# A change to a kernel

A Trainium2 kernel in Tile. Each change is traced through the code before it is run; then its result is given, and at the end why.

## The inputs

From the reference program:

~~~python
D_MODEL = 1024
BATCH = 1
SEQ = 1024
DEPTH = 1
PLE_DIM = 256
MLA_HEADS = 8
QK_NOPE = 64
QK_ROPE = 32
V_HEAD = 64
Q_LORA = 384
KV_LORA = 256
ROPE_THETA = 10000.0
Q_BLOCK = 128
SSM_WIDTH = 512
SSM_GROUP = 16
SSM_GROUPS = SSM_WIDTH // SSM_GROUP
SSM_STATE = 64
DT_MIN = 1e-3
DT_MAX = 1e-1
D_FF = 2816
LN_EPS = 1e-5
RMS_EPS = 1e-6
ALPHA = (2.0 * DEPTH) ** 0.25
BETA = (8.0 * DEPTH) ** -0.25
MLA_WIDTH = MLA_HEADS * V_HEAD
SPLIT_POINTS = (Q_LORA,
                Q_LORA + KV_LORA,
                Q_LORA + KV_LORA + QK_ROPE,
                Q_LORA + KV_LORA + QK_ROPE + SSM_WIDTH,
                Q_LORA + KV_LORA + QK_ROPE + SSM_WIDTH + D_MODEL)
IN_COLS = Q_LORA + KV_LORA + QK_ROPE + SSM_WIDTH + 2 * D_MODEL
kernel_name = "hybrid_mla_s5_macaron_deepnorm_encoder"
_first_inputs = setup_inputs
_narrow_inputs = setup_inputs
~~~

The reference program's inputs, by name, type and shape:

~~~text
x: float32 [1, 1024, 1024]
p: float32 [1, 1, 1024, 256]
ffn1_w1: float32 [1, 1024, 2816]
ffn1_w3: float32 [1, 1024, 2816]
ffn1_w2: float32 [1, 2816, 1024]
ln1_g: float32 [1, 1024]
ln1_b: float32 [1, 1024]
w_in: float32 [1, 1024, 3232]
q_norm_g: float32 [1, 384]
kv_norm_g: float32 [1, 256]
w_uq: float32 [1, 384, 8, 96]
w_uk: float32 [1, 256, 8, 64]
w_uv: float32 [1, 256, 8, 64]
w_o_attn: float32 [1, 512, 1024]
ssm_lam_re_f: float32 [1, 32, 64]
ssm_lam_im_f: float32 [1, 32, 64]
ssm_log_dt_f: float32 [1, 32]
ssm_b_re_f: float32 [1, 32, 64, 16]
ssm_b_im_f: float32 [1, 32, 64, 16]
ssm_c_re_f: float32 [1, 32, 16, 64]
ssm_c_im_f: float32 [1, 32, 16, 64]
ssm_lam_re_b: float32 [1, 32, 64]
ssm_lam_im_b: float32 [1, 32, 64]
ssm_log_dt_b: float32 [1, 32]
ssm_b_re_b: float32 [1, 32, 64, 16]
ssm_b_im_b: float32 [1, 32, 64, 16]
ssm_c_re_b: float32 [1, 32, 16, 64]
ssm_c_im_b: float32 [1, 32, 16, 64]
ssm_d: float32 [1, 32, 16]
w_glu: float32 [1, 512, 512]
w_o_ssm: float32 [1, 512, 1024]
w_out: float32 [1, 1024, 1024]
ln2_g: float32 [1, 1024]
ln2_b: float32 [1, 1024]
ffn2_w1: float32 [1, 1024, 2816]
ffn2_w3: float32 [1, 1024, 2816]
ffn2_w2: float32 [1, 2816, 1024]
ln3_g: float32 [1, 1024]
ln3_b: float32 [1, 1024]
ple_w_proj: float32 [1, 256, 1024]
ple_w_gate: float32 [1, 1024, 1024]
ln4_g: float32 [1, 1024]
ln4_b: float32 [1, 1024]
~~~

## The kernel

This version passes the check below. Parts that the changes do not touch are left out, as marked.

~~~python
from contextlib import ExitStack
from itertools import chain
import concourse.bass as bass
from concourse import mybir
from concourse.masks import make_identity
from concourse._compat import with_exitstack
F32 = mybir.dt.float32
F32R = mybir.dt.float32r
BF16 = mybir.dt.bfloat16
I32 = mybir.dt.int32
AF = mybir.ActivationFunctionType
ALU = mybir.AluOpType
AX = mybir.AxisListType
PSUM = bass.MemoryType.PSUM
DRAM = bass.MemoryType.DRAM
ALPHA = 2.0 ** 0.25
LN_EPS = 1e-5
RMS_EPS = 1e-6
D = 1024
NF = 22
# ... lines 21 to 28 stand in the diff
    enter = ctx.enter_context
    V, S, G, PE = nc.vector, nc.scalar, nc.gpsimd, nc.tensor
    cst = enter(tc.tile_pool(name="cst", bufs=1))
    wts = enter(tc.tile_pool(name="wts", bufs=3))
    xts = enter(tc.tile_pool(name="xts", bufs=4))
    sml = enter(tc.tile_pool(name="sml", bufs=4))
    dram = enter(tc.tile_pool(name="dram", bufs=1, space=DRAM))
    pup = enter(tc.tile_pool(name="pup", bufs=2, space=PSUM))
    pdn = enter(tc.tile_pool(name="pdn", bufs=4, space=PSUM))
    idt = cst.tile([128, 128], F32, name="idt")
    make_identity(nc, idt)
    def split(src, hi, lo):
        S.activation(hi, src, AF.Copy)
        V.tensor_tensor(out=lo, in0=src, in1=hi.bitcast(F32), op=ALU.subtract)
    def load_raw(src, n=1024):
        raw = wts.tile([128, n], F32, tag="raw", bufs=RAW, name="raw")
        nc.sync.dma_start(raw, src)
        return raw
    def wload(src, tag="u", pool=None, bufs=None, n=1024):
        pool = pool or wts
        raw = load_raw(src, n)
        hi = pool.tile([128, n], F32R, tag=tag + "h", bufs=bufs, name="whi")
        lo = pool.tile([128, n], F32R, tag=tag + "l", bufs=bufs, name="wlo")
        split(raw, hi, lo)
        return hi, lo
    def mm3(out, pairs):
        n, last = 0, 3 * len(pairs) - 1
        for (ah, al), (bh, bl) in pairs:
            for a, b in ((ah, bh), (ah, bl), (al, bh)):
                PE.matmul(out, lhsT=a, rhs=b, start=(n == 0), stop=(n == last))
                n += 1
    def xtiles():
        hi = [xts.tile([128, 8, 512], F32R, tag="x", name="xhi") for _ in range(2)]
        lo = [xts.tile([128, 8, 512], F32R, tag="x", name="xlo") for _ in range(2)]
        return hi, lo
    def up(ps, w, xT, h):
        wh, wl = w
        mm3(ps, [((wh[:, k * 128:k * 128 + 128], wl[:, k * 128:k * 128 + 128]),
                  (xT[0][h][:, k, :], xT[1][h][:, k, :])) for k in range(8)])
    def up_pair(ps, ws, xT, h):
        for k in range(8):
            ks = slice(k * 128, k * 128 + 128)
            for p, (wh, wl) in zip(ps, ws):
# ... lines 72 to 83 stand in the diff
                        op0=ALU.add, op1=ALU.mult)
        scratch = pool.tile([128, 1024], BF16, tag="s", bufs=2, name="scr")
        S.activation(scratch, a, AF.Square, bias=nm, accum_out=sq)
        V.tensor_scalar(out=v, in0=sq, scalar1=1.0 / D, scalar2=LN_EPS, op0=ALU.mult, op1=ALU.add)
        S.activation(sq, v, AF.Sqrt)
        V.reciprocal(y, sq)
        V.tensor_tensor(out=sq, in0=y, in1=y, op=ALU.mult)
        V.tensor_tensor(out=sq, in0=sq, in1=v, op=ALU.mult)
        V.tensor_scalar(out=sq, in0=sq, scalar1=-0.5, scalar2=1.5, op0=ALU.mult, op1=ALU.add)
        V.tensor_tensor(out=rs, in0=y, in1=sq, op=ALU.mult)
        if out is not None:
            cs = [slice(c, c + 512) for c in (0, 512)]
            for c in cs:
                V.scalar_tensor_tensor(out=a[:, c], in0=a[:, c], scalar=nm, in1=gt[:, c], op0=ALU.add, op1=ALU.mult)
            for c in cs:
                V.scalar_tensor_tensor(out=a[:, c], in0=a[:, c], scalar=rs, in1=bt[:, c], op0=ALU.mult, op1=ALU.add)
                nc.sync.dma_start(out[:, c], a[:, c])
            return
        V.tensor_tensor(out=nm, in0=nm, in1=rs, op=ALU.mult)
        S.activation(a, a, AF.Identity, bias=nm, scale=rs)
        G.tensor_tensor(out=a, in0=a, in1=gt, op=ALU.mult)
        V.tensor_tensor(out=a, in0=a, in1=bt, op=ALU.add)
    def transpose_in(a, j, xT, late):
        hi, lo = xT
        h, c = divmod(j, 4)
        cs = slice(c * 128, c * 128 + 128)
        n = 4 if late else 8
        for k0 in range(0, 8, n):
            t = (pdn if late else pup).tile([128, n * 128], F32, tag="dn" if late else "up", name="tln")
# ... lines 113 to 123 stand in the diff
            while ready:
                bring(True)
        for j, sums in steps:
            layer_norm(acc[j], sums, gt, bt, pool)
            ready.append(j)
            if len(ready) > lag:
                bring(False)
# ... lines 131 to 137 stand in the diff
                mm3(p, [((h[0][:, js], h[1][:, js]), (w[0][:, ns], w[1][:, ns]))
                        for h, w in zip(hs, ws)])
                a = acc[j][:, ns]
                if first or last:
                    V.scalar_tensor_tensor(out=a, in0=a, scalar=ALPHA if first else 1.0, in1=p,
                                           op0=ALU.mult, op1=ALU.add,
                                           accum_out=sums[:, n:n + 1] if last else None)
# ... lines 145 to 181 stand in the diff
    gbd = dram.tile([8, 128, 1024], F32, name="gbd")
    mbd = dram.tile([8, 128, 1024], F32, name="mbd")
    latd = dram.tile([6, 128, 1024], F32, name="latd")
    rmsd = dram.tile([2, 128, 1024], F32, name="rmsd")
    ud = dram.tile([4, 128, 1024], F32, name="ud")
    zd = dram.tile([4, 128, 1024], F32, name="zd")
    def half(state, h):
        for w, p in zip(*state):
            up(p[:, h * 512:h * 512 + 512], w, x1T, h)
    def begin(jobs):
        state = ([wload(A[src][m]) for src, m, _, _ in jobs],
                 [pup.tile([128, 1024], F32, tag="up", name="pg") for _ in jobs])
        half(state, 0)
        return state
    def project(ev, jobs, state=None):
        state = state or begin(jobs)
        half(state, 1)
        for (_, m, func, dst), p in zip(jobs, state[1]):
            o = ev.tile([128, 1024], F32, tag="ev", bufs=2, name="og")
            S.activation(o, p, func)
            nc.sync.dma_start(dst[m], o)
        return o
# ... lines 204 to 244 stand in the diff
    def latents(ev, tp):
        ones = tp.tile([128, 128], F32R, name="ones")
        G.memset(ones.bitcast(F32), 1.0)
        def t(tag, dt=F32):
            return tp.tile([128, 512], dt, tag=tag, name="r" + tag)
        for i, (m0, n) in enumerate(((0, 3), (3, 2))):
            tot = [t("t0"), t("t1")]
            for m in range(m0, m0 + n):
                o = project(ev, [("w_lat", m, AF.Copy, latd)])
                for h in range(2):
                    sq = tot[h] if m == m0 else t(f"t{2 + h}")
                    S.activation(sq, o[:, h * 512:h * 512 + 512], AF.Square)
# ... lines 257 to 261 left out
                p = pdn.tile([128, 512], F32, tag="dn", name="pms")
# ... lines 263 to 275 left out
    def attention(ap, ssm_out, second):
        Ps, qs, vts, pts, wq = {}, {}, {}, {}, []
        ap.tile([128, 1024], F32, tag="P", bufs=3, name="P0")
# ... lines 279 to 284 left out
        G.tensor_tensor(out=kr, in0=kr, in1=tab, op=ALU.mult)
# ... lines 286 to 291 left out
        def values(hd):
            w = wload(A["w_uv"][hd // 4], n=512)
            vt = bp.tile([128, 8, 512], F32R, tag="vt", bufs=1, name="vt")
            for j in range(8):
                p = pdn.tile([128, 512], F32, tag="dn", name="pv")
                js = slice(j * 128, j * 128 + 128)
# ... lines 298 to 303 left out
        def keys(pr):
            w = wload(A["w_uk"][pr], n=256)
            for h in range(2):
                sl = slice(h * 512, h * 512 + 512)
                p = pdn.tile([128, 512], F32, tag="dn", name="pk")
# ... lines 309 to 313 left out
        def queries(hd, h):
            e = hd % 2
            R = (even, odd)[e]
            if h == 0:
                wq[:] = wload(A["w_uq"][hd], n=384)
                qs[hd] = [ap.tile([128, 1024], F32R, tag=t, bufs=2, name=t) for t in ("qh", "ql")]
# ... lines 320 to 322 left out
            sl = slice(h * 512, h * 512 + 512)
            qh, ql = (q[:, sl] for q in qs[hd])
            p = pdn.tile([128, 512], F32, tag="dn", name="pq")
# ... lines 326 to 335 left out
        def weights(i):
            hd, n = divmod(i, 8)
# ... lines 338 to 340 left out
            cs = slice(n * 128, n * 128 + 128)
            p = pup.tile([128, 1024], F32, tag="up", name="ps")
            for h in range(2):
                sl = slice(h * 512, h * 512 + 512)
                mm3(p[:, sl], [((qh[r, cs], ql[r, cs]), (kh[r, sl], kl[r, sl]))])
            mx = sml.tile([128, 1], F32, tag="mx", name="mx")
            sm = sml.tile([128, 1], F32, tag="sm", name="sm")
            V.reduce_max(mx, p, axis=AX.X)
            V.tensor_scalar(out=mx, in0=mx, scalar1=-SCALE, scalar2=None, op0=ALU.mult)
            P = ap.tile([128, 1024], F32, tag="P", bufs=3, name="P")
            S.activation(P, p, AF.Exp, bias=mx, scale=SCALE, accum_out=sm)
            V.reciprocal(sm, sm)
            G.tensor_scalar(out=P, in0=P, scalar1=sm, scalar2=1.0, op0=ALU.mult, op1=ALU.mult)
            Ps[i] = P
# ... lines 355 to 363 stand in the diff
                tp = pdn.tile([128, 512], F32, tag="dn", name="tpp")
                for k in range(4):
                    PE.transpose(tp[:, k * 128:k * 128 + 128],
                                 P[:, (q * 4 + k) * 128:(q * 4 + k) * 128 + 128], idt)
                h, l = pts[i // 2][q]
                split(tp.rearrange("p (k n) -> p k n", k=4), h[:, :, cs], l[:, :, cs])
        def mix(i):
            hd, n = divmod(i, 4)
            pr, e = divmod(hd, 2)
            vt, pt = vts[hd // 4], pts.pop(i)
            p = pdn.tile([128, 512], F32, tag="dn", name="pov")
            c0 = (pr % 2) * 256 + e * 128
# ... lines 376 to 383 left out
            cs = slice(n * 256, n * 256 + 256)
            S.activation(Oh[r, pr, cs], o[r], AF.Copy)
            G.tensor_tensor(out=Ol[r, pr, cs], in0=o[r], in1=Oh[r, pr, cs].bitcast(F32), op=ALU.subtract)
        def ahead(i):
            hd, n = divmod(i, 8)
# ... lines 389 to 404 left out
        bp = second()
# ... lines 406 to 422 left out
    aside, left = ExitStack(), ExitStack()
    pool = lambda stack, name, **kw: stack.enter_context(
        tc.tile_pool(name=name, bufs=1, reuse_waits="tile", **kw))
    sp = pool(left, "s5")
    s5p = pool(left, "s5p")
    step = s5_branch(tc, A, ud, zd, sp, s5p, dram, pdn, idt)
# ... lines 429 to 435 left out
        for _ in range(1 if t in (0, 7) else 2):
            project(sp, [gates.pop(0)])
    last = next(step)
# ... lines 439 to 451 left out
    sh, sl_ = [shp.tile([128, 4, 1024], F32R, name=n) for n in ("sh", "sl")]
    with tc.tile_pool(name="s5z", bufs=1, reuse_waits="tile") as zp:
# ... lines 454 to 456 left out
        wg = [wload(A["w_glu"][i]) for i in range(2)]
# ... lines 458 to 469 left out
        for m in range(4):
            w = wg[m // 2]
            p = pup.tile([128, 1024], F32, tag="up", name="pglu")
            for h in range(2):
                cs = slice(h * 512, h * 512 + 512)
# ... lines 475 to 490 left out
    gt = []
    def ssm_out(ms):
        for mm in ms:
            w = wload(A["w_o_ssm"][mm])
            for m in (2 * mm, 2 * mm + 1):
                if m % 4 == 0:
                    gt[:] = [xts.tile([128, 4, 1024], F32, tag="x", name="gb")]
                    for i in range(4):
                        nc.sync.dma_start(gt[0][:, i, :], gbd[m + i])
                o = gt[0][:, m % 4, :]
                p = pup.tile([128, 1024], F32, tag="up", name="pyb")
                for h in range(2):
                    sl = slice(h * 512, h * 512 + 512)
                    mm3(p[:, sl], [(wk, (sh[:, k, sl], sl_[:, k, sl])) for k, wk in enumerate(slab4(w, m % 2))])
                    V.tensor_tensor(out=o[:, sl], in0=o[:, sl], in1=p[:, sl], op=ALU.mult)
                nc.sync.dma_start(mbd[m], o)
    mp = pool(left, "mla")
    def second():
        shs.close()
        return pool(aside, "mlb", side="right")
# ... lines 511 to 521 stand in the diff
            if m % 4 == 0:
                mg[:] = [xts.tile([128, 4, 1024], F32, tag="x", name="mg") for _ in range(2)]
                for t, src in zip(mg, (mbd, gad)):
                    for i in range(4):
                        nc.sync.dma_start(t[:, i, :], src[m + i])
            mb, ga = [t[:, m % 4, :] for t in mg]
            hh = fp.tile([128, 1024], F32R, tag="hh", bufs=HB, name="mh")
            hl = fp.tile([128, 1024], F32R, tag="hl", bufs=HB, name="ml")
            hs.append((hh, hl))
            p = pup.tile([128, 1024], F32, tag="up", name="pya")
            for h in range(2):
                sl = slice(h * 512, h * 512 + 512)
                mm3(p[:, sl], [(wk, (Oh[:, k, sl], Ol[:, k, sl])) for k, wk in enumerate(slab4(w, m % 2))])
# ... lines 535 to 537 left out
                split(t, hh[:, sl], hl[:, sl])
        def mix():
            todo = None
            for c0, c1 in ((0, 2), (2, 5), (5, 8)):
                hs, ws = [], []
                for m in range(c0, c1):
                    if m % 2 == 0:
                        w = wload(A["w_o_attn"][m // 2])
                    merge(m, w, hs, ws)
                if todo:
                    for step in down(acc, *todo, c0 == 2, False):
                        pass
                todo = hs, ws
# ... lines 551 to 597 stand in the diff
    V, S, G, PE = nc.vector, nc.scalar, nc.gpsimd, nc.tensor
    MUL, ADD, SUB = ALU.mult, ALU.add, ALU.subtract
    def tile(shape, tag, bufs=1, dt=F32):
        return pool.tile([128] + shape, dt, tag=tag, bufs=bufs, name=tag)
    def load(name, shape):
        t = tile(shape, name)
        nc.sync.dma_start(t, A[name])
        return t
    slots, room = {}, []
    def t32(name):
        if name not in slots:
            if not room:
                t = tile([16, 32], ("t2", "t3", "Xr")[len(slots) // 16])
# ... lines 611 to 615 left out
    def ts(out, a, s1, op0, s2=None, op1=None, eng=G):
# ... lines 617 to 625 left out
        G.tensor_scalar(out=w, in0=a, scalar1=s, scalar2=None, op0=op0)
        G.tensor_tensor(out=out, in0=w, in1=b, op=op1)
# ... lines 628 to 635 left out
        ts(q, z, 1.4426950408889634, MUL, MAGIC, ADD, eng=V)
        ts(q, q, MAGIC, SUB, eng=V)
# ... lines 638 to 640 left out
        ts(p, p, 1.0, ADD, eng=V)
        ts(q, q, 127.0, ADD, 0.0, ALU.max, eng=V)
        ts(q, q, 8388608.0, MUL, eng=V)
# ... lines 644 to 650 left out
    def sincos(sn, cs, x):
# ... lines 652 to 657 left out
        s0, c0, b0, h0 = t32("s0"), t32("c0"), t32("b0"), t32("h0")
# ... lines 659 to 662 left out
        ts(c0, p2, 1.0, ADD, eng=V)
# ... lines 664 to 692 left out
    dt, mag, sn, cs = t32("dt"), t32("mag"), t32("sn"), t32("cs")
# ... lines 694 to 737 left out
    for i, src in enumerate((Pr, Pi)):
# ... lines 739 to 771 left out
    def gen(t):
# ... lines 773 to 781 left out
        V.tensor_scalar(out=Vi, in0=Vi, scalar1=-1.0, scalar2=None, op0=MUL)
# ... lines 783 to 786 left out
            ps = pdn.tile([128, 512], F32, tag="dn", name="pw")
# ... lines 788 to 793 left out
        for src, o in zip((br, bi), bd):
# ... lines 795 to 797 left out
        pk = pdn.tile([128, 512], F32, tag="dn", name="pkx")
# ... lines 799 to 807 left out
        V.scalar_tensor_tensor(out=K[0:64, c], in0=eye[0:64, :], scalar=dsk[0:64, t:t + 1], in1=K[0:64, c],
                               op0=MUL, op1=ADD)
        nc.sync.dma_start(kd[t], K[0:64, :])
        M = tile([4, 128], "M", 2)
# ... lines 812 to 818 left out
    def scan(t, ops):
# ... lines 820 to 822 left out
            e = pdn.tile([128, 512], F32, tag="dn", name="pe")
# ... lines 824 to 830 left out
        t1, t2, t3, t4 = [tile([4, 128], f"t{i}") for i in range(4)]
# ... lines 832 to 840 left out
        X = x1, x3 = tile([4, 128], "Xr"), tile([4, 128], "Xi")
# ... lines 842 to 853 left out
    def read_out(t, ops, X):
        Vf, _, M, _ = ops
        yp = pdn.tile([128, 512], F32, tag="dn", name="py")
        for g in range(4):
            o = yp[:, g * 128:g * 128 + 128]
            PE.matmul(o, lhsT=M[:, g, :], rhs=U[:, 4 * t + g, :], start=True, stop=False)
            for i in range(2):
                last = PE.matmul(o, lhsT=Vf[i][:, g, :], rhs=X[i][:, g, :], start=False, stop=(i == 1))
# ... lines 862 to 875 left out
    for t in range(8):
        X = scan(t, ops)
        nxt = gen(t + 1) if t < 7 else None
        yield
        last = read_out(t, ops, X)
        ops = nxt
    yield last
def pack(inputs):
# ... lines 884 to 886 left out
    def slab(w):
        k, m = w.shape
        return w.reshape(k // 128, 128, m // 128, 128).transpose(2, 1, 0, 3).reshape(m // 128, 128, k)
    def slab2(w):
        t = slab(w)
        m, _, k = t.shape
        return t.reshape(m // 2, 2, 128, k).transpose(0, 2, 1, 3).reshape(m // 2, 128, 2 * k)
    def rows2(w):
        k, n = w.shape
        return w.reshape(k // 256, 2, 128, n).transpose(0, 2, 1, 3).reshape(k // 256, 128, 2 * n)
    x = a["x"][0]
    out["x"] = x
    out["xT"] = x.reshape(128, 2, 4, 8, 128).transpose(1, 4, 3, 2, 0).reshape(2, 128, 8, 512)
# ... lines 900 to 906 stand in the diff
    kr = w[:, 640:672]
    ks = np.concatenate([kr[:, 16:], kr[:, :16]], 1)
    out["w_lat"] = slab(np.concatenate([w[:, :640], ks, kr, kr, ks], 1))
    out["w_u"] = slab(w[:, 672:1184])
    out["w_ga"], out["w_gb"] = slab(w[:, 1184:2208]), slab(w[:, 2208:3232])
    out["norm_g"] = np.concatenate([a["q_norm_g"][0], a["kv_norm_g"][0]]).reshape(5, 128).T
    uq = a["w_uq"][0]
    cols = []
    for h in range(HEADS):
        n, r = uq[:, h, :64], uq[:, h, 64:]
        s = np.concatenate([r[:, 16:], r[:, :16]], 1)
        cols += [n, r, s] if h % 2 == 0 else [s, r, n]
# ... lines 919 to 964 left out
~~~

## The check

Each version is built for the chip and then run in the instruction-level simulator with its race detector on. The run must end, and the outputs must be finite and agree with the reference within bounds. A version can fail by a data race, a semaphore race, a deadlock, NaN or inf, wrong values, a read of memory that it has not written, or a refusal by the build. The simulator fills memory that was never written with NaN and refuses most reads of bytes that still belong to an earlier tile. Tile gives a tile its slot at its first write; tiles of one tag take their slots in the order in which the code first writes them, while other ready work may be reordered; a deadlock over slots is found when the kernel is built.

## Change 1, to the kernel above

~~~diff
--- before.py
+++ after.py
@@ -21,8 +21,10 @@
 HEADS = 8
 SCALE = 96.0 ** -0.5
 CH = 3
-HB = 4
+HB = 3
 RAW = 4
+NP = NF // 2
+DUOS = [(p, min(2, NP - p)) for p in range(0, NP, 2)]
 @with_exitstack
 def layer_kernel(ctx, tc, A):
     nc = tc.nc
@@ -72,12 +74,10 @@
                 for i, (a, b) in enumerate(((wh, xT[0]), (wh, xT[1]), (wl, xT[0]))):
                     PE.matmul(p, lhsT=a[:, ks], rhs=b[h][:, k, :],
                               start=(k == 0 and i == 0), stop=(k == 7 and i == 2))
-    def ln_params(g, b):
-        gt = cst.tile([128, D], F32, tag="lng", name="lng")
-        bt = cst.tile([128, D], F32, tag="lnb", name="lnb")
-        nc.sync.dma_start(gt, g.to_broadcast([128, D]))
-        nc.sync.dma_start(bt, b.to_broadcast([128, D]))
-        return gt, bt
+    def ln_params(t, g, b):
+        for i, src in enumerate((g, b)):
+            nc.sync.dma_start(t[:, i, :], src.to_broadcast([128, D]))
+        return t[:, 0, :], t[:, 1, :]
     def layer_norm(a, sums, gt, bt, pool, out=None):
         nm, sq, v, y, rs = [sml.tile([128, 1], F32, tag=f"ln{i}", name=f"ln{i}") for i in range(5)]
         V.tensor_scalar(out=nm, in0=sums[:, 0:1], scalar1=sums[:, 1:2], scalar2=-1.0 / D,
@@ -113,11 +113,50 @@
             for k in range(n):
                 PE.transpose(t[:, k * 128:k * 128 + 128], a[:, (k0 + k) * 128:(k0 + k) * 128 + 128], idt)
             split(t.rearrange("p (k n) -> p k n", k=n), hi[h][:, k0:k0 + n, cs], lo[h][:, k0:k0 + n, cs])
-    def norm_in(steps, acc, gt, bt, xT, pool, done=None, lag=3):
+    def blocks_of(xa, tb, tc_, td):
+        a, b = slice(0, 4), slice(4, 8)
+        return {1: [t[:, a, :] for t in xa], 2: [t[:, b, :] for t in xa],
+                6: [t[:, a, :] for t in tb], 5: [t[:, b, :] for t in tb],
+                7: [t[:, a, :] for t in tc_], 3: [t[:, b, :] for t in tc_],
+                4: [td[:, a, :], td[:, b, :]]}
+    def transpose_sums(a, j, X, pool):
+        (xa, tb, tc_, td), c = X, j % 4
+        cs = slice(c * 128, c * 128 + 128)
+        def turned(src):
+            t = pup.tile([128, 1024], F32, tag="up", name="tln")
+            for k in range(8):
+                PE.transpose(t[:, k * 128:k * 128 + 128], src[:, k * 128:k * 128 + 128], idt)
+            return t
+        def k8(t):
+            return t.rearrange("p (k n) -> p k n", n=128)
+        if j < 4:
+            t = turned(a[j])
+            split(k8(t), xa[0][:, :, cs], xa[1][:, :, cs])
+            return
+        l, r = slice(0, 512), slice(512, 1024)
+        t1 = turned(a[j - 4])
+        pool = pool[0]
+        o = pool.tile([128, 1024], F32, tag="v", bufs=4, name="xo")
+        S.activation(o, t1, AF.Copy)
+        t2 = turned(a[j])
+        p = pool.tile([128, 1024], F32, tag="v", bufs=4, name="xp")
+        V.tensor_tensor(out=p[:, r], in0=t2[:, l], in1=o[:, l], op=ALU.subtract)
+        V.tensor_tensor(out=p[:, l], in0=t2[:, r], in1=p[:, r], op=ALU.subtract)
+        split(k8(p), tb[0][:, :, cs], tb[1][:, :, cs])
+        q = pool.tile([128, 1024], F32, tag="v", bufs=4, name="xq")
+        S.activation(q[:, r], t2[:, r], AF.Copy)
+        V.tensor_tensor(out=q[:, l], in0=q[:, r], in1=t2[:, l], op=ALU.subtract)
+        G.tensor_tensor(out=o[:, l], in0=o[:, r], in1=p[:, l], op=ALU.subtract)
+        split(k8(q), tc_[0][:, :, cs], tc_[1][:, :, cs])
+        split(k8(o[:, l]), td[:, 0:4, cs], td[:, 4:8, cs])
+    def norm_in(steps, acc, gt, bt, xT, pool, done=None, lag=3, sums_in=None):
         ready = []
         def bring(late):
             j = ready.pop(0)
-            transpose_in(acc[j], j, xT, late)
+            if sums_in:
+                transpose_sums(acc, j, xT, sums_in)
+            else:
+                transpose_in(acc[j], j, xT, late)
             if done:
                 done(j)
         def finish():
@@ -131,7 +170,7 @@
         return finish
     def down(acc, hs, ws, first, last):
         for j in range(8):
-            sums = sml.tile([128, 2], F32, tag="sums", name="sums")
+            sums = sml.tile([128, 2], F32, tag="sums", bufs=8, name="sums")
             for n in range(2):
                 js, ns = slice(j * 128, j * 128 + 128), slice(n * 512, n * 512 + 512)
                 p = pdn.tile([128, 512], F32, tag="dn", name="pd")
@@ -145,37 +184,160 @@
                 else:
                     V.tensor_tensor(out=a, in0=a, in1=p, op=ALU.add)
             yield j, sums
-    def ffn(fp, acc, xT, w1, w3, w2, lead=None, between=None, after_first=None):
-        cuts = [0, 1] + list(range(1 + CH, NF + 1, CH))
-        for c0, c1 in zip(cuts, cuts[1:]):
-            hs, ws = [], []
-            for m in range(c0, c1):
-                a, b = lead() if m == 0 and lead else (wload(w1[m]), wload(w3[m]))
-                ws.append(wload(w2[m], "d", fp, CH))
-                pa = pup.tile([128, 1024], F32, tag="up", name="pa")
-                pb = pup.tile([128, 1024], F32, tag="up", name="pb")
-                hh = fp.tile([128, 1024], F32R, tag="hh", bufs=HB, name="hh")
-                hl = fp.tile([128, 1024], F32R, tag="hl", bufs=HB, name="hl")
-                hs.append((hh, hl))
-                for h in range(2):
-                    sl = slice(h * 512, h * 512 + 512)
-                    if m == 0 and lead:
-                        up_pair((pa[:, sl], pb[:, sl]), (a, b), xT, h)
-                    else:
-                        up(pa[:, sl], a, xT, h)
-                        up(pb[:, sl], b, xT, h)
-                    if m == 0 and h == 0 and between:
-                        between()
-                    s = fp.tile([128, 512], F32, tag="s", bufs=2, name="s")
-                    S.activation(s, pa[:, sl], AF.Silu)
-                    V.scalar_tensor_tensor(out=s, in0=s, scalar=0.5, in1=pb[:, sl],
-                                           op0=ALU.mult, op1=ALU.mult)
-                    split(s, hh[:, sl], hl[:, sl])
-            if c0 == 0 and after_first:
-                after_first()
-            for step in down(acc, hs, ws, c0 == 0, c1 == NF):
-                if c1 == NF:
-                    yield step
+    def prod(out, a, b, first):
+        n = 0
+        for k in range(4):
+            ks = slice(k * 128, k * 128 + 128)
+            for x, y in ((a[0], b[0]), (a[0], b[1]), (a[1], b[0])):
+                PE.matmul(out, lhsT=x[:, ks], rhs=y[:, k, :], start=(first and n == 0), stop=(n == 11),
+                          skip_group_check=True)
+                n += 1
+    def slabs_in(src, p):
+        return load_raw(src[p]), load_raw(src[p + NP])
+    def sums_of(fp, r1, r2, hl=None):
+        l, r = slice(0, 512), slice(512, 1024)
+        if hl is None:
+            hl = [wts.tile([128, 1024], F32R, tag=t, name=n) for t, n in (("uh", "whi"), ("ul", "wlo"))]
+            split(r1, *hl)
+        c = fp.tile([128, 1024], F32, tag="v", bufs=4, name="c")
+        V.tensor_tensor(out=c[:, r], in0=r2[:, l], in1=r2[:, r], op=ALU.add)
+        V.tensor_tensor(out=c[:, l], in0=c[:, r], in1=r1[:, l], op=ALU.subtract)
+        sh, sl = [wts.tile([128, 1024], F32R, tag=t, name=n) for t, n in (("uh", "shi"), ("ul", "slo"))]
+        split(c, sh, sl)
+        V.tensor_tensor(out=r2[:, l], in0=r1[:, l], in1=r2[:, l], op=ALU.subtract)
+        th, tl = [fp.tile([128, 1024], F32R, tag="v", bufs=4, name=n) for n in ("thi", "tlo")]
+        split(r2, th, tl)
+        V.tensor_tensor(out=r1[:, l], in0=r1[:, r], in1=c[:, l], op=ALU.subtract)
+        f = fp.tile([128, 1024], F32R, tag="v", bufs=4, name="fhl")
+        split(r1[:, l], f[:, l], f[:, r])
+        return {1: (hl[0][:, l], hl[1][:, l]), 2: (hl[0][:, r], hl[1][:, r]),
+                6: (sh[:, l], sl[:, l]), 5: (sh[:, r], sl[:, r]),
+                7: (th[:, l], tl[:, l]), 4: (th[:, r], tl[:, r]), 3: (f[:, l], f[:, r])}
+    def ffn_up(fp, X, w1, w3, hd, lead):
+        l, r = slice(0, 512), slice(512, 1024)
+        def big(name):
+            return fp.tile([128, 1024], F32, tag="a", bufs=8, name=name)
+        def product(A, B, left, right, d21, begun=None):
+            xy, z = begun or start(A, B)
+            x, y = xy[:, l], xy[:, r]
+            S.activation(left[:, l], x, AF.Copy)
+            prod(x, A[6], B[6], False)
+            V.tensor_tensor(out=left[:, l], in0=left[:, l], in1=z, op=ALU.add)
+            S.activation(left[:, r], x, AF.Copy)
+            prod(y, A[5], B[5], True)
+            S.activation(right[:, r], y, AF.Copy)
+            prod(x, A[7], B[7], False)
+            V.tensor_tensor(out=right[:, r], in0=right[:, r], in1=x, op=ALU.add)
+            prod(y, A[3], B[3], False)
+            V.tensor_tensor(out=left[:, r], in0=left[:, r], in1=y, op=ALU.add)
+            prod(x, A[4], B[4], False)
+            d21(x)
+        def banks():
+            return (pup.tile([128, 1024], F32, tag="up", name="pxy"),
+                    pdn.tile([128, 512], F32, tag="dn", name="pz"))
+        def start(A, B):
+            xy, z = banks()
+            prod(xy[:, l], A[1], B[1], True)
+            prod(z, A[2], B[2], True)
+            return xy, z
+        for p in range(NP):
+            begun = None, None
+            if p == 0:
+                rest, begun = lead(banks, start)
+                A1 = rest[0]()
+            else:
+                A1 = sums_of(fp, *slabs_in(w1, p))
+            s1, s2 = big("s1"), big("s2")
+            product(A1, X, s1, s2, lambda x: S.activation(s2[:, l], x, AF.Silu), begun[0])
+            S.activation(s1, s1, AF.Silu)
+            S.activation(s2[:, r], s2[:, r], AF.Silu)
+            A3 = rest[1]() if p == 0 else sums_of(fp, *slabs_in(w3, p))
+            e1, e2 = big("e1"), big("e2")
+            def times(x):
+                V.scalar_tensor_tensor(out=s2[:, l], in0=s2[:, l], scalar=0.5, in1=x, op0=ALU.mult, op1=ALU.mult)
+            product(A3, X, e1, e2, times, begun[1])
+            V.scalar_tensor_tensor(out=s1, in0=s1, scalar=0.5, in1=e1, op0=ALU.mult, op1=ALU.mult)
+            V.scalar_tensor_tensor(out=s2[:, r], in0=s2[:, r], scalar=0.5, in1=e2[:, r],
+                                   op0=ALU.mult, op1=ALU.mult)
+            c1, c2 = big("c1"), big("c2")
+            G.tensor_tensor(out=c1[:, l], in0=s1[:, r], in1=s2[:, r], op=ALU.add)
+            G.tensor_tensor(out=c1[:, r], in0=c1[:, l], in1=s1[:, l], op=ALU.subtract)
+            G.tensor_tensor(out=c2[:, l], in0=s1[:, l], in1=s1[:, r], op=ALU.subtract)
+            G.tensor_tensor(out=c2[:, r], in0=s2[:, l], in1=c1[:, r], op=ALU.subtract)
+            for i, t in ((1, s1[:, l]), (2, s2[:, l]), (4, s2[:, r]), (5, c1[:, l]), (6, c1[:, r]),
+                         (7, c2[:, l]), (3, c2[:, r])):
+                nc.sync.dma_start(hd[i - 1][p // 2][:, p % 2, :], t)
+    def ffn_down(fp, acc, hd, w2, homes):
+        W, ends = {}, {}
+        sums = [sml.tile([128, 2], F32, tag="sums", bufs=8, name="sums") for _ in range(8)]
+        def block(i, q):
+            p, n = DUOS[q]
+            t, o = (W[i], p) if p < 8 else (ends[i[0]], 3 * i[1] + p - 8)
+            return t[:, o:o + n, :]
+        def fetch(i):
+            if i[0] not in ends:
+                ends[i[0]] = homes["end", i[0]]("w2e", F32)
+            W[i] = homes[i]("w2w", F32)
+            for q in range(len(DUOS)):
+                p, n = DUOS[q]
+                nc.sync.dma_start(block(i, q), w2[i[0], i[1]][:, p:p + n, :])
+        X = [pdn.tile([128, 512], F32, tag="dn", name="pd") for _ in range(4)]
+        yt = []
+        count = {}
+        def add(out, j, n, ps, first, last):
+            a = acc[j][:, n * 512:n * 512 + 512]
+            if first or last:
+                V.scalar_tensor_tensor(out=a, in0=a, scalar=ALPHA if first else 1.0, in1=ps, op0=ALU.mult, op1=ALU.add,
+                                       accum_out=sums[j][:, n:n + 1] if last else None)
+            else:
+                V.tensor_tensor(out=a, in0=a, in1=ps, op=ALU.add)
+        b11, b12, b21, b22 = (0, 0), (0, 1), (1, 0), (1, 1)
+        stages = ((1, 0, True, [(0, 0, True, False)]), (5, 1, True, [(4, 1, True, False)]),
+                  (6, 0, False, [(0, 1, True, False)]), (3, 1, False, [(0, 1, False, True)]),
+                  (7, 0, False, [(4, 1, False, True)]), (2, 1, True, [(0, 0, False, True)]),
+                  (4, 0, False, [(4, 0, True, True)]))
+        want = {1: b11, 5: b12, 6: b22, 2: b21}
+        right = {1: b11, 5: b11, 6: b11, 3: b22, 7: b12, 2: b21, 4: b11}
+        less = {5: (b12, b11), 6: (b22, b11), 7: (b22, b12), 4: (b21, b11)}
+        for i, bank, fresh, reads in stages:
+            if i in want:
+                fetch(want[i])
+            if bank == 1 and fresh:
+                yy = [pup.tile([128, 1024], F32, tag="up", name="pdy") for _ in range(2)]
+                Y = [t[:, c:c + 512] for t in yy for c in (0, 512)]
+            P = Y if bank else X
+            held = []
+            for q, (p, n) in enumerate(DUOS):
+                h = load_raw(hd[i - 1][q].rearrange("p a b -> p (a b)")[:, 0:n * 512], n * 512)
+                w = block(right[i], q)
+                if i in less:
+                    x, y = (block(b, q) for b in less[i])
+                    V.tensor_tensor(out=w, in0=x, in1=y, op=ALU.subtract)
+                hh, hl = [wts.tile([128, 1024], F32R, tag=t, name=o) for t, o in (("uh", "hh"), ("ul", "hl"))]
+                wh, wl = [fp.tile([128, 1024], F32R, tag="v", bufs=4, name=o) for o in ("wh", "wl")]
+                split(h[:, 0:n * 512], hh[:, 0:n * 512], hl[:, 0:n * 512])
+                split(w, *[t[:, 0:n * 512].rearrange("p (a b) -> p a b", a=n) for t in (wh, wl)])
+                held.append((p, n, hh, hl, wh, wl))
+                if i == 4 and q == 4:
+                    continue
+                def part(t, first_p=held[0][0]):
+                    for p, n, hh, hl, wh, wl in held:
+                        for a in range(n):
+                            ts = slice(a * 512 + t * 128, a * 512 + t * 128 + 128)
+                            ws = slice(a * 512, a * 512 + 512)
+                            for m, (x, y) in enumerate(((hh, wh), (hh, wl), (hl, wh))):
+                                PE.matmul(P[t], lhsT=x[:, ts], rhs=y[:, ws], start=(fresh and p + a == 0 and m == 0),
+                                          stop=(p + a == NP - 1 and m == 2), skip_group_check=True)
+                for t in range(4):
+                    part(t)
+                    if q == len(DUOS) - 1:
+                        for j, nn, first, last in reads:
+                            add(None, j + t, nn, P[t], first, last)
+                        if i == 4:
+                            yield 4 + t, sums[4 + t]
+                held = []
+                if i == 4 and q < 4:
+                    yield q, sums[q]
     def tok(t):
         return t.rearrange("(p j) d -> j p d", j=8)
     gad = dram.tile([8, 128, 1024], F32, name="gad")
@@ -204,41 +366,85 @@
     gates = ([("w_gb", m, AF.Sigmoid, gbd) for m in range(8)]
              + [("w_ga", m, AF.Sigmoid, gad) for m in range(8)])
     x1d = dram.tile([8, 128, 1024], F32, name="x1d")
+    def xx(name, dt=F32R, shape=(128, 8, 512)):
+        return xts.tile(list(shape), dt, tag="x", name=name)
+    hd = dram.tile([7, 6, 128, 2, 512], F32, name="hd")
     with tc.tile_pool(name="f1", bufs=1, reuse_waits="tile") as fp:
-        acc = [fp.tile([128, 1024], F32, tag="acc", bufs=8, name="acc") for _ in range(8)]
-        xT = xtiles()
-        def lead():
+        def fx(name, dt=F32R, shape=(128, 8, 512)):
+            return fp.tile(list(shape), dt, tag="x", bufs=3, name=name)
+        xa, tb, tcs = [[f(n + e) for e in "hl"] for f, n in ((fx, "xa"), (xx, "tb"), (xx, "tc"))]
+        td = fx("td")
+        def lead(banks, start):
             ws = []
             for name in ("ffn1_w1", "ffn1_w3"):
-                raw = wts.tile([128, 1024], F32, tag="raw", bufs=RAW, name="raw")
+                raw = load_raw_tile()
                 hl = [wts.tile([128, 1024], F32R, tag=t, name=n) for t, n in (("uh", "whi"), ("ul", "wlo"))]
                 ws.append((raw, hl, A[name][0]))
             def part(c):
                 for raw, (hi, lo), src in ws:
                     nc.sync.dma_start(raw[:, c], src[:, c])
                     split(raw[:, c], hi[:, c], lo[:, c])
-            for h in range(2):
-                for k in range(8):
-                    if h == 0 and k == 0:
-                        part(slice(0, 256))
-                    if h == 0 and k == 2:
-                        part(slice(256, 1024))
-                    if k % 2 == 0:
-                        raw = fp.tile([128, 2, 512], F32, tag=("hh", "hl")[k // 2 % 2], bufs=HB, name="rawx")
-                    nc.sync.dma_start(raw[:, k % 2], A["xT"][h, :, k, :])
-                    split(raw[:, k % 2], xT[0][h][:, k, :], xT[1][h][:, k, :])
-            return [w[1] for w in ws]
-        ln = []
-        def load_acc():
-            for j in range(8):
-                nc.sync.dma_start(acc[j], tok(A["x"])[j])
-            ln.extend(ln_params(A["ln1_g"], A["ln1_b"]))
+            raws = [[None] * 4, [None] * 4]
+            def bring(h, kp):
+                raw = raws[h][kp] = fp.tile([128, 2, 512], F32, tag="a", bufs=8, name="rawx")
+                for i in range(2):
+                    nc.sync.dma_start(raw[:, i], A["xT"][h, :, 2 * kp + i, :])
+                return raw
+            part(slice(0, 256))
+            for kp in range(4):
+                raw = bring(0, kp)
+                for i in range(2):
+                    k = 2 * kp + i
+                    split(raw[:, i], xa[0][:, k, :], xa[1][:, k, :])
+                if kp == 0:
+                    part(slice(256, 1024))
+            B = blocks_of(xa, tb, tcs, td)
+            bk = [banks() for _ in range(2)]
+            for i, (x, y) in ((1, (0, 512)), (2, (512, 1024))):
+                n = 0
+                for k in range(4):
+                    ks = slice(x + k * 128, x + k * 128 + 128)
+                    for (xy, z), (_, (wh, wl), _) in zip(bk, ws):
+                        o = xy[:, 0:512] if i == 1 else z
+                        for m, (u, v) in enumerate(((wh, 0), (wh, 1), (wl, 0))):
+                            PE.matmul(o, lhsT=u[:, ks], rhs=B[i][v][:, k, :], start=(k == 0 and m == 0),
+                                      stop=(k == 3 and m == 2), skip_group_check=True)
+            for kp in range(2):
+                bring(1, kp), bring(1, kp + 2)
+            r2 = [load_raw(A[n][NP]) for n in ("ffn1_w1", "ffn1_w3")]
+            t2s = []
+            for kp in range(2):
+                k = 2 * kp
+                t1, b21, b12, b22 = raws[0][kp], raws[0][kp + 2], raws[1][kp], raws[1][kp + 2]
+                V.tensor_tensor(out=t1, in0=b12, in1=t1, op=ALU.subtract)
+                t2 = fp.tile([128, 2, 512], F32, tag="v", bufs=4, name="t2")
+                V.tensor_tensor(out=t2, in0=b22, in1=t1, op=ALU.subtract)
+                split(t2, tb[0][:, k:k + 2, :], tb[1][:, k:k + 2, :])
+                t2s.append(t2)
+            for kp in range(2):
+                k = 2 * kp
+                t1, b21, b12, b22 = raws[0][kp], raws[0][kp + 2], raws[1][kp], raws[1][kp + 2]
+                split(t1, tb[0][:, k + 4:k + 6, :], tb[1][:, k + 4:k + 6, :])
+                G.tensor_tensor(out=b12, in0=b22, in1=b12, op=ALU.subtract)
+                G.tensor_tensor(out=b21, in0=b21, in1=t2s[kp], op=ALU.subtract)
+                split(b12, tcs[0][:, k:k + 2, :], tcs[1][:, k:k + 2, :])
+                split(b22, tcs[0][:, k + 4:k + 6, :], tcs[1][:, k + 4:k + 6, :])
+                split(b21, td[:, k:k + 2, :], td[:, k + 4:k + 6, :])
+            return [lambda i=i: sums_of(fp, ws[i][0], r2[i], ws[i][1]) for i in range(2)], bk
+        def load_raw_tile():
+            return wts.tile([128, 1024], F32, tag="raw", bufs=RAW, name="raw")
+        ffn_up(fp, blocks_of(xa, tb, tcs, td), A["ffn1_w1"], A["ffn1_w3"], hd, lead)
+        acc = [fp.tile([128, 1024], F32, tag="a", bufs=8, name="acc") for _ in range(8)]
+        homes = {(0, 0): fx, ("end", 0): fx, (0, 1): xx, (1, 1): xx, ("end", 1): xx, (1, 0): xx}
+        dn = ffn_down(fp, acc, hd, A["ffn1_w2"], homes)
+        for j in range(8):
+            nc.sync.dma_start(acc[j], tok(A["x"])[j])
         def spill(j):
             nc.sync.dma_start(x1d[j], acc[j])
-        steps = ffn(fp, acc, xT, A["ffn1_w1"], A["ffn1_w3"], A["ffn1_w2"], lead, None, load_acc)
-        first = next(steps)
+        first = next(dn)
+        ln = ln_params(fx("ln", F32, (128, 2, 1024)), A["ln1_g"], A["ln1_b"])
         x1T = xtiles()
-        finish = norm_in(chain([first], steps), acc, *ln, x1T, fp, spill)
+        finish = norm_in(chain([first], dn), acc, *ln, x1T, fp, spill)
         us = [("w_u", m, AF.Copy, ud) for m in range(4)]
         state = begin(us[:2])
         finish()
@@ -355,9 +561,8 @@
         def turn(i):
             P = Ps.pop(i)
             if i % 2 == 0:
-                where = [("pt0", "pt1"), ("lng", "lnb")][i % 4 // 2], ("pt0", "pt1")
-                pts[i // 2] = [[(bp if tag[0] == "p" else cst).tile([128, 4, 256], F32R, tag=tag, name="pt",
-                                                                    bufs=2 if tag[0] == "p" else 1)
+                where = [("pt0", "pt1"), ("ps0", "ps1")][i % 4 // 2], ("pt0", "pt1")
+                pts[i // 2] = [[bp.tile([128, 4, 256], F32R, tag=tag, name="pt", bufs=2 if tag[1] == "t" else 1)
                                 for tag in tags] for tags in where]
             cs = slice((i % 2) * 128, (i % 2) * 128 + 128)
             for q in range(2):
@@ -511,11 +716,13 @@
     Oh, Ol = attention(mp, ssm_out, second)
     left.close()
     aside.close()
+    x2d = dram.tile([8, 128, 1024], F32, name="x2d")
+    fa = enter(tc.tile_pool(name="fa", bufs=1, reuse_waits="tile"))
     with tc.tile_pool(name="f2", bufs=1, reuse_waits="tile") as fp:
-        acc = [fp.tile([128, 1024], F32, tag="acc", bufs=8, name="acc") for _ in range(8)]
+        acc = [fa.tile([128, 1024], F32, tag="a", bufs=8, name="acc") for _ in range(8)]
         for j in range(8):
             nc.sync.dma_start(acc[j], x1d[j])
-        gt, bt = ln_params(A["ln2_g"], A["ln2_b"])
+        gt, bt = ln_params(fp.tile([128, 2, 1024], F32, name="ln"), A["ln2_g"], A["ln2_b"])
         mg = []
         def merge(m, w, hs, ws):
             ws.append(wload(A["w_out"][m], "d", fp, CH))
@@ -551,47 +758,86 @@
             yield from down(acc, *todo, False, True)
         steps = mix()
         first = next(steps)
-        x2T = xtiles()
-        finish = norm_in(chain([first], steps), acc, gt, bt, x2T, fp)
-        gt, bt = ln_params(A["ln3_g"], A["ln3_b"])
-        steps = ffn(fp, acc, x2T, A["ffn2_w1"], A["ffn2_w3"], A["ffn2_w2"], None, finish)
-        first = next(steps)
-        x3T = xtiles()
-        finish = norm_in(chain([first], steps), acc, gt, bt, x3T, fp, lag=1)
-        gt, bt = ln_params(A["ln4_g"], A["ln4_b"])
-        pT = [wload(A["pT"][k], "h", fp, HB) for k in range(2)]
-        sums4 = []
-        for n in range(2):
-            ns = slice(n * 512, n * 512 + 512)
-            wg = [wload(A["ple_w_gate"][n, i], "d", fp, CH) if i > 2 else wload(A["ple_w_gate"][n, i])
-                  for i in range(4)]
-            wp = wload(A["ple_w_proj"][n], "d", fp, CH)
-            for j in range(8):
-                if n == 0 and j == 4:
-                    finish()
-                h, c = divmod(j, 4)
-                cs, js = slice(c * 128, c * 128 + 128), slice(j * 128, j * 128 + 128)
-                p = pdn.tile([128, 512], F32, tag="dn", name="pgate")
-                mm3(p, [((x3T[0][h][:, k, cs], x3T[1][h][:, k, cs]),
-                         tuple(w[:, (k % 2) * 512:(k % 2) * 512 + 512] for w in wg[k // 2]))
-                        for k in range(8)])
-                q = pdn.tile([128, 512], F32, tag="dn", name="pproj")
-                mm3(q, [((pT[k][0][:, js], pT[k][1][:, js]),
-                         tuple(w[:, k * 512:k * 512 + 512] for w in wp)) for k in range(2)])
-                s = fp.tile([128, 512], F32, tag="s", bufs=2, name="gs")
-                S.activation(s, p, AF.Sigmoid)
-                V.tensor_tensor(out=s, in0=s, in1=q, op=ALU.mult)
-                if n == 0:
-                    sums4.append(sml.tile([128, 2], F32, tag="sums4", bufs=8, name="sums4"))
-                V.scalar_tensor_tensor(out=acc[j][:, ns], in0=acc[j][:, ns], scalar=ALPHA, in1=s,
-                                       op0=ALU.mult, op1=ALU.add, accum_out=sums4[j][:, n:n + 1])
-                if n == 1:
-                    out = tok(A["out"])[j]
-                    if j > 5:
-                        layer_norm(acc[j], sums4[j], gt, bt, fp, out)
-                    else:
-                        layer_norm(acc[j], sums4[j], gt, bt, fp)
-                        nc.sync.dma_start(out, acc[j])
+        xa, tb = [[xx(n + e) for e in "hl"] for n in ("xa", "tb")]
+        X2, late = [xa, tb, None, None], [None]
+        def store(j):
+            nc.sync.dma_start(x2d[j], acc[j])
+        finish = norm_in(chain([first], steps), acc, gt, bt, X2, fp, store, 4, late)
+    fb = enter(tc.tile_pool(name="fb", bufs=1, reuse_waits="tile"))
+    class Both:
+        def tile(self, *args, **kw):
+            return (fa if kw.get("tag") == "a" else fb).tile(*args, **kw)
+    def x16(name, dt=F32R, shape=(128, 8, 512)):
+        return fb.tile(list(shape), dt, tag="x", bufs=3, name=name)
+    fp = Both()
+    late[0] = fp
+    X2[2:] = [[x16("tch"), x16("tcl")], x16("td")]
+    def lead2(banks, start):
+        rs = [slabs_in(A["ffn2_" + n], 0) for n in ("w1", "w3")]
+        hls, begun = [], []
+        for r1, _ in rs:
+            hl = [wts.tile([128, 1024], F32R, tag=t, name=n) for t, n in (("uh", "whi"), ("ul", "wlo"))]
+            split(r1, *hl)
+            hls.append(hl)
+            l, r = slice(0, 512), slice(512, 1024)
+            begun.append(start({1: [t[:, l] for t in hl], 2: [t[:, r] for t in hl]}, blocks_of(*X2)))
+        finish()
+        return [lambda i=i: sums_of(fp, *rs[i], hls[i]) for i in range(2)], begun
+    ffn_up(fp, blocks_of(*X2), A["ffn2_w1"], A["ffn2_w3"], hd, lead2)
+    acc = [fa.tile([128, 1024], F32, tag="a", bufs=8, name="acc") for _ in range(8)]
+    dn = ffn_down(fp, acc, hd, A["ffn2_w2"], {(0, 0): xx, ("end", 0): xx, (0, 1): xx, (1, 1): xx,
+                                               ("end", 1): x16, (1, 0): x16})
+    for j in range(8):
+        nc.sync.dma_start(acc[j], x2d[j])
+    first = next(dn)
+    gt, bt = ln_params(x16("ln", F32, (128, 2, 1024)), A["ln3_g"], A["ln3_b"])
+    x3T = [[f(n) for _ in range(2)] for f, n in ((xx, "xhi"), (x16, "xlo"))]
+    finish = norm_in(chain([first], dn), acc, gt, bt, x3T, fp, lag=2)
+    gt, bt = ln_params(x16("ln", F32, (128, 2, 1024)), A["ln4_g"], A["ln4_b"])
+    pq = xx("pq", F32R, (128, 4, 1024))
+    pT = []
+    for k in range(2):
+        split(load_raw(A["pT"][k]), pq[:, 2 * k, :], pq[:, 2 * k + 1, :])
+        pT.append((pq[:, 2 * k, :], pq[:, 2 * k + 1, :]))
+    sums4 = []
+    wq = xx("wq", F32R, (128, 4, 1024))
+    for n in range(2):
+        ns = slice(n * 512, n * 512 + 512)
+        def extra(i, src):
+            if n == 0:
+                hl = [fp.tile([128, 1024], F32R, tag="v", bufs=4, name=m) for m in ("whi", "wlo")]
+            else:
+                hl = [wq[:, 2 * i + e, :] for e in range(2)]
+            split(load_raw(src), *hl)
+            return hl
+        wg = [extra(0, A["ple_w_gate"][n, i]) if i > 2 else wload(A["ple_w_gate"][n, i]) for i in range(4)]
+        wp = extra(1, A["ple_w_proj"][n])
+        for j in range(8):
+            if n == 0 and j == 4:
+                finish()
+            h, c = divmod(j, 4)
+            cs, js = slice(c * 128, c * 128 + 128), slice(j * 128, j * 128 + 128)
+            p = pdn.tile([128, 512], F32, tag="dn", name="pgate")
+            mm3(p, [((x3T[0][h][:, k, cs], x3T[1][h][:, k, cs]),
+                     tuple(w[:, (k % 2) * 512:(k % 2) * 512 + 512] for w in wg[k // 2]))
+                    for k in range(8)])
+            q = pdn.tile([128, 512], F32, tag="dn", name="pproj")
+            mm3(q, [((pT[k][0][:, js], pT[k][1][:, js]),
+                     tuple(w[:, k * 512:k * 512 + 512] for w in wp)) for k in range(2)])
+            s = fp.tile([128, 512], F32, tag="s", bufs=2, name="gs")
+            S.activation(s, p, AF.Sigmoid)
+            V.tensor_tensor(out=s, in0=s, in1=q, op=ALU.mult)
+            if n == 0:
+                sums4.append(sml.tile([128, 2], F32, tag="sums", bufs=8, name="sums4"))
+            V.scalar_tensor_tensor(out=acc[j][:, ns], in0=acc[j][:, ns], scalar=ALPHA, in1=s,
+                                   op0=ALU.mult, op1=ALU.add, accum_out=sums4[j][:, n:n + 1])
+            if n == 1:
+                out = tok(A["out"])[j]
+                if j > 5:
+                    layer_norm(acc[j], sums4[j], gt, bt, fp, out)
+                else:
+                    layer_norm(acc[j], sums4[j], gt, bt, fp)
+                    nc.sync.dma_start(out, acc[j])
 MAGIC = 12582912.0
 def s5_branch(tc, A, ud, zd, keep, pool, dram, pdn, idt):
     nc = tc.nc
@@ -900,7 +1146,8 @@
     out["pT"] = a["p"][0, 0].reshape(128, 8, 2, 128).transpose(2, 3, 1, 0).reshape(2, 128, 1024)
     for f in ("ffn1", "ffn2"):
         out[f + "_w1"], out[f + "_w3"] = slab(a[f + "_w1"][0]), slab(a[f + "_w3"][0])
-        out[f + "_w2"] = a[f + "_w2"][0].reshape(NF, 128, 1024)
+        w2 = a[f + "_w2"][0].reshape(2, NP, 128, 2, 512)
+        out[f + "_w2"] = w2.transpose(0, 3, 2, 1, 4)
     for i in range(1, 5):
         out[f"ln{i}_g"], out[f"ln{i}_b"] = a[f"ln{i}_g"], a[f"ln{i}_b"]
     w = a["w_in"][0]
~~~

### Trace

1. The hunks in order.
 - Constants: HB 4→3, NP=11, DUOS gives five pairs and one single.
 - `ln_params` takes a tile; `blocks_of` and `transpose_sums` are new; `norm_in` gains `sums_in`; tag "sums" gets bufs=8.
 - `ffn` becomes `ffn_up` and `ffn_down`, seven products in place of eight, through DRAM `hd`; tags "uh", "ul", "v", "a", "raw", PSUM tags "up" and "dn".
 - First feed-forward: a new `lead`, tags "x" in `fp` (3) and `xts` (4).
 - Attention: `lng`/`lnb` replaced by `ps0`/`ps1` in `bp`.
 - Merge phase: `acc` in pool `fa`, `X2`, lag 4, `late`.
 - Second feed-forward: pool `fb`, `lead2`, then the PLE tail.
 - `pack`: a new w2 layout.

2. Algebra of `product`. With x=P1, x+P6 is U2, left-left is P1+z, and y=P5 goes to right-right; then x+P7 is added to it. y+P3 is added to left-right, and x+P4 is the last block. `blocks_of` gives 5 as B12-B11, 6 as B22-T1, 7 as B22-B12 and 4 as B21-T2, which `lead` builds in that sense: `V.tensor_tensor(out=t2, in0=b22, in1=t1, op=ALU.subtract)`. `sums_of` gives S1 to S4 likewise. The signs agree.

3. `ffn_down`. Stage 5 sets b11:=b12-b11, stage 6 b11:=b22-b11, stage 7 b12:=b22-b12, stage 4 b11:=b21-b11. Stage 2 restarts Y and is added to (0,0), and stage 4 ends X for rows 4..7, column half 0. `first` carries ALPHA once for every (j, n), and `accum_out` appears once for each. Index `hd[i - 1][p // 2][:, p % 2, :]` for p=10 is [5], part 0, and q=5 reads `0:n*512` with n=1. Correct.

4. PSUM operands. x and y are the two 512-column halves of one pair of banks, and the Trainium skill's page on PSUM says `first_mm` clears the whole 2 KiB bank and that alone. So `prod(y, A[5], B[5], True)` does not disturb x. Each Vector instruction has one PSUM input (z, x, y or P[t]), and GpSimd's new operands are all SBUF.

5. SBUF space of `f1`, KiB per partition: "x" 3×16=48, "a" 8×4=32, "v" 4×4=16, "s" 4, sum 100. The old: acc 32, hh/hl 32, d 24, s 4, with `lng`/`lnb` 8 beside it in `cst`, sum 100. Equal, and "sums4" has gone from `sml`. The second phase: `fa` 32 plus `fb` 48+16+4, again 100. Space closes.

6. Slots in `lead` of the first feed-forward. raw: two for w1/w3, two for r2, four of four. "uh": two; `rest[0]()` takes the third, `rest[1]()` needs w1's, last read by the matmuls in `lead`. "a": eight `rawx` of eight, all done before s1 is needed. PSUM: two `pxy` fill "up" and two `pz` take two of "dn"; nothing else asks for "up" before `product` has finished with the first. This one runs through.

7. The change to HB=3 in `mix`. hh for m=0,1,2 fills three slots; m=3 needs m=0's, which the first `down` frees, and that is written after the merges of 2..4. Is this a cycle? The first `down` reads only hs and ws of m=0,1 and its own "dn" and acc tiles, so it is ready work that may go ahead; tag "d" with CH=3 already asked for the same lookahead at m=3. The second `down` reads m=2,3,4, which fit three slots. No cycle.

8. `norm_in` of the merge phase: lag 4, so `bring` at steps j=4..7 handles 0..3. Each takes the `j < 4` branch and writes only xa. `ready` then holds 4..7, left for `finish()`. That is called in `lead2`, after `late[0] = fp` and `X2[2:]` are set, so the names resolve; `acc` lives in `fa`, still open.

9. The order inside `lead2`. The loop `for r1, _ in rs:` runs twice, each time calling `start`, which calls `banks()`: `pup.tile([128, 1024], F32, tag="up", name="pxy")`. `start` writes it: `prod(xy[:, l], A[1], B[1], True)`. xa is complete, so both are written. `pup` has `bufs=2`, and no "up" call overrides it: both slots are now held.

10. Next comes `finish()`, so `transpose_sums` for j=4: `t1 = turned(a[j - 4])`, that is `t = pup.tile([128, 1024], F32, tag="up", name="tln")`, written by `PE.transpose`. It needs an "up" slot. When is a `pxy` freed? Only after its last reader, `d21(x)` at the end of `product`. Before that stands `prod(x, A[6], B[6], False)`, whose B[6] is `tb`'s first half over all 512 columns.

11. Who writes those columns? `split(k8(p), tb[0][:, :, cs], tb[1][:, :, cs])` in `transpose_sums`, fed by t1 and t2, the very `tln` tiles that wait. Could a `tln` get its slot ahead of the second `pxy`? No: tiles of one tag are first written in code order, and both `start` calls precede `finish()`. Could one `pxy` be given back early? `begun[0]` and `begun[1]` both go to products that read tb, tc and td. The ring is closed: `tln` waits for `pxy`, `pxy` for `product`, `product` for tb, tb for `tln`.

12. Does the `late` argument open a way through "dn"? In `transpose_in` it picks `pdn`, but `norm_in` calls `transpose_sums(acc, j, xT, sums_in)` without it, and `turned` always uses `pup`. Two "dn" slots are free there, but nothing uses them.

13. The tail. `wq` and `pq` take `xx` slots behind W and x3T; `extra` with n==0 uses two "v" tiles twice, four of four. `pack` gives w2 as [column half, row half, 128, NP, 512], matching `w2[i[0], i[1]]` if the block index is (row, column)… `b12=(0, 1)` would then fetch column half 0, row half 1.

14. Correction of step 13: `reshape(2, NP, 128, 2, 512).transpose(0, 3, 2, 1, 4)` puts axis 0 (row half) first and axis 3 (column half) second, so b12 is row 0, column 1. The layout is right.

15. Weighing. Algebra, space and layout hold. The slot ring of steps 9 to 11 does not depend on timing, and it is met while the slots are allotted at the build, before any simulation. The forecast is a deadlock over the "up" slots in `lead2`.

Verdict before the run: it deadlocks (chance of passing: 4 in 100).

### Result

The version deadlocked.

~~~text
DeadlockException: Deadlock detected!
Tile raw_13125 (needed by I-13126, InstDMACopy from kernel.py::47) is waiting for a slot of tag 'raw' (without tag= or offset=, a tile's tag is its name) of pool 'wts' (bufs=4); all of that tag's slots are held by raw_12734, raw_12736, raw_12738, raw_12740.
Tile s1_12954 (needed by I-12956, InstActivation from kernel.py::223) is waiting for a slot of tag 'a' of pool 'fa' (bufs=8); all of that tag's slots are held by acc_11612, acc_11613, acc_11614, acc_11615, acc_11616, acc_11617, acc_11618, acc_11619.
Tile tln_12802 (needed by I-12803, InstMatmult from kernel.py::128) is waiting for a slot of tag 'up' of pool 'pup' (bufs=2); all of that tag's slots are held by pxy_12746, pxy_12776.
If the tiles on a line above must be live at the same time, raise bufs= for their tag or give some of them another tag.
  line 1208, in kernel: with _tile.TileContext(nc, schedule_with_timeline_sim=True) as tc:
~~~

## Trying a fix

Steps 9 to 11 found this ring: `pxy_12746` and `pxy_12776` hold both "up" slots, so `tln_12802` waits. The other lines follow from it: `s1_12954` waits for the eight `acc`, `raw_13125` for four slabs. Starting one product early suffices.

~~~diff
--- before.py
+++ after.py
@@ -781,5 +781,5 @@
             hls.append(hl)
             l, r = slice(0, 512), slice(512, 1024)
-            begun.append(start({1: [t[:, l] for t in hl], 2: [t[:, r] for t in hl]}, blocks_of(*X2)))
+        begun.append(None if begun else start({1: [t[:, l] for t in hl], 2: [t[:, r] for t in hl]}, blocks_of(*X2)))
         finish()
         return [lambda i=i: sums_of(fp, *rs[i], hls[i]) for i in range(2)], begun
~~~

One `pxy` leaves one "up" slot for `finish()`: `t1` is copied to `o` and released before `t2` needs it. The second product meets `None` and calls `start` itself, after the first has its operands. The four "v" slots hold three tiles per step, and "uh" and "raw" still fit. A second fault may hide in the tail, where `xx` and `x16` slots rotate through `W`, `ln`, `x3T`, `pq` and `wq`; counted, they close. Chance of passing: 77 in 100.

The patched version was refused by the build.

~~~text
IndexError: list index out of range
  line 1209, in kernel: layer_kernel(tc, aps)
  line 786, in layer_kernel: ffn_up(fp, blocks_of(*X2), A["ffn2_w1"], A["ffn2_w3"], hd, lead2)
  line 258, in ffn_up: product(A3, X, e1, e2, times, begun[1])
~~~

### A second try, on top of the first

The run says nothing against the first cause: its patch was at fault, and the build stopped before any slot was allotted. The `begun.append(...)` line was handed in at eight spaces of indentation, but the body of `for r1, _ in rs:` stands at twelve. So it ran once, after the loop: `begun` was empty, one `start` was appended, and the list has length one. `begun[0]` serves `product(A1, X, s1, s2, ...)`; `begun[1]` at line 258 is past the end, as the IndexError says. That single `start` would also have used the `hl` of `w3` for the product of `w1`. This repair puts the line back into the loop, where the first pass appends the started product and the second appends `None`.

~~~diff
--- before.py
+++ after.py
@@ -781,5 +781,5 @@
             hls.append(hl)
             l, r = slice(0, 512), slice(512, 1024)
-        begun.append(None if begun else start({1: [t[:, l] for t in hl], 2: [t[:, r] for t in hl]}, blocks_of(*X2)))
+            begun.append(None if begun else start({1: [t[:, l] for t in hl], 2: [t[:, r] for t in hl]}, blocks_of(*X2)))
         finish()
         return [lambda i=i: sums_of(fp, *rs[i], hls[i]) for i in range(2)], begun
~~~

Inside the loop the list gets two entries: the started product of `w1`, and `None`, for which `product` calls `start` with A3 itself. One `pxy` is then held during `finish()`, and `t1` and `t2` of each step pass through the other "up" slot, so the ring of steps 9 to 11 is open. The `acc` and raw slabs follow. The remaining risk is a fault that the deadlock hid, in the `xx` and `x16` rotation of the tail or in its values. Chance of passing: 77 in 100.

The patched version passed the check.

The run confirms that one `pxy` open across `finish()` fits, and that the rest of the change, the tail included, agrees with the reference; it was not run on a chip. The patch cures the fault for the check. It gives up the early start of the product of `w3` in `lead2`. The `lead` of the first feed-forward keeps both starts and needs no mending, since it asks for no third "up" tile.

## Why change 1 failed

Two printed facts decide the case: the message gives tag 'up' of pool 'pup' two slots (`bufs=2`), and the check says that tiles of one tag are first written in code order. Before the change, `finish` also ran with both "up" tiles open, as `between()` after the first half of `pa` and `pb`. `transpose_in` was protected by its `late` argument, which took its tile from `pdn`; `transpose_sums` has no such argument.

On a chip. The build stops while the instructions are being ordered, so no program exists and nothing reaches a chip.

The trace in hindsight. The forecast was right, and by the real cause. Steps 9 to 11 decided it, and step 12 rightly shut the way through "dn".

Step 13 is false at "[column half, row half, 128, NP, 512]": `transpose(0, 3, 2, 1, 4)` gives row half first, then column half, as step 14 then says. Step 4 is inexact where it gives each Vector instruction one PSUM input: the new ones have at most one, those of `sums_of` have none, and its list leaves out the `tln` tiles.

The failing run itself settled the "up" ring. The pass of the patched version bears out the algebra of steps 2 and 3, the space of step 5 and the layout of step 14 as parts of one whole; no run tested the algebra or the layout alone. No second fault of the change showed: the IndexError came from the first patch.

To carry over. When a change keeps tiles of a tag open across a call, count that tag's slots at the call and check whether the call needs one of them to produce what the last use of the open tiles waits for.
